# Rescheduling of the softmax and dense-gate stamping steps among the expert-picking units in the sample pass's `routing_and_gates`

A Trainium2 kernel in raw Bass, reviewed for correctness before it was run.

## The reference

~~~python
import math
import jax, jax.numpy as jnp
from jax import lax
import numpy as np
D_MODEL = 1024
BATCH = 1
SEQ = 256
DEPTH = 1
DEC_BATCH = 1
DEC_SEQ = 512
PAST_LEN = 128
GRID_W = 64
N_HEADS = 16
N_KV_HEADS = 4
HEAD_DIM = 64
ATTN_Q_WIDTH = N_HEADS * HEAD_DIM
ATTN_KV_WIDTH = N_KV_HEADS * HEAD_DIM
ROPE_THETA = 10000.0
Q_BLOCK = 128
SG_WIDTH = 1024
SG_GROUPS = 8
SG_GROUP_DIM = SG_WIDTH // SG_GROUPS
SG_CHUNK = 128
N_BRANCHES = 2
IN_SPLITS = (ATTN_Q_WIDTH,
             ATTN_Q_WIDTH + ATTN_KV_WIDTH,
             ATTN_Q_WIDTH + 2 * ATTN_KV_WIDTH,
             ATTN_Q_WIDTH + 2 * ATTN_KV_WIDTH + 2 * SG_WIDTH)
IN_WIDTH = ATTN_Q_WIDTH + 2 * ATTN_KV_WIDTH + 2 * SG_WIDTH + N_BRANCHES * D_MODEL
N_MEM = 256
XA_HEADS = 4
XA_HEAD_DIM = D_MODEL // XA_HEADS
PEER_HEADS = 8
PEER_N_KEYS = 128
PEER_N_EXPERTS = PEER_N_KEYS * PEER_N_KEYS
PEER_D_KEY = 256
PEER_HALF = PEER_D_KEY // 2
PEER_TOPK = 16
PEER_TOKEN_BLOCK = 128
EPS = 1e-6
kernel_name = 'hybrid_gqa_sgu_peer_encoder'
def rmsnorm(x, g):
    x32 = x.astype(jnp.float32)
    y = x32 * lax.rsqrt(jnp.mean(x32 * x32, axis=-1, keepdims=True) + EPS)
    return (y * g.astype(jnp.float32)).astype(x.dtype)
def axial_rope_tables(n_tokens):
    rows = n_tokens // GRID_W
    row_pos = jnp.repeat(jnp.arange(rows, dtype=jnp.float32), GRID_W)
    col_pos = jnp.tile(jnp.arange(GRID_W, dtype=jnp.float32), rows)
    n_freq = HEAD_DIM // 4
    inv_freq = ROPE_THETA ** (-jnp.arange(n_freq, dtype=jnp.float32) / n_freq)
    ang_r = row_pos[:, None] * inv_freq[None, :]
    ang_c = col_pos[:, None] * inv_freq[None, :]
    return jnp.cos(ang_r), jnp.sin(ang_r), jnp.cos(ang_c), jnp.sin(ang_c)
def _rotate(x, cos, sin):
    x1, x2 = jnp.split(x, 2, axis=-1)
    c = cos[None, :, None, :]
    s = sin[None, :, None, :]
    return jnp.concatenate([x1 * c - x2 * s, x2 * c + x1 * s], axis=-1)
def apply_axial_rope(x, cos_r, sin_r, cos_c, sin_c):
    x32 = x.astype(jnp.float32)
    xr, xc = jnp.split(x32, 2, axis=-1)
    out = jnp.concatenate([_rotate(xr, cos_r, sin_r), _rotate(xc, cos_c, sin_c)], axis=-1)
    return out.astype(x.dtype)
def block_attention(q, k, v):
    B, S = q.shape[0], q.shape[1]
    n_blk = S // Q_BLOCK
    grp = N_HEADS // N_KV_HEADS
    scale = 1.0 / math.sqrt(HEAD_DIM)
    qb = q.reshape(B, n_blk, Q_BLOCK, N_KV_HEADS, grp, HEAD_DIM).transpose(1, 0, 3, 4, 2, 5)
    def one_block(q_blk):
        s = jnp.einsum('bkgqd,bskd->bkgqs', q_blk, k).astype(jnp.float32) * scale
        p = jax.nn.softmax(s, axis=-1).astype(v.dtype)
        return jnp.einsum('bkgqs,bskd->bkgqd', p, v)
    o = lax.map(one_block, qb)
    return o.transpose(1, 0, 4, 2, 3, 5).reshape(B, S, ATTN_Q_WIDTH)
def spatial_gating(z, norm_g, w_s, b_s):
    B, S = z.shape[0], z.shape[1]
    u, v = jnp.split(z, 2, axis=-1)
    v = rmsnorm(v, norm_g)
    vc = v.reshape(B, S // SG_CHUNK, SG_CHUNK, SG_GROUPS, SG_GROUP_DIM)
    sv = jnp.einsum('gpq,bnqgc->bnpgc', w_s, vc) + b_s.T[:, :, None]
    return u * sv.reshape(B, S, SG_WIDTH)
def cross_attention(h, mem_n, wq, wkv, wo):
    B, S = h.shape[0], h.shape[1]
    M = mem_n.shape[1]
    q = (h @ wq).reshape(B, S, XA_HEADS, XA_HEAD_DIM)
    k, v = jnp.split(mem_n @ wkv, 2, axis=-1)
    k = k.reshape(B, M, XA_HEADS, XA_HEAD_DIM)
    v = v.reshape(B, M, XA_HEADS, XA_HEAD_DIM)
    s = jnp.einsum('bshd,bmhd->bhsm', q, k).astype(jnp.float32) * (1.0 / math.sqrt(XA_HEAD_DIM))
    p = jax.nn.softmax(s, axis=-1).astype(v.dtype)
    o = jnp.einsum('bhsm,bmhd->bshd', p, v).reshape(B, S, D_MODEL)
    return o @ wo
def peer_ffn(h, w_q, sub_k1, sub_k2, e_down, e_up):
    B, S, D = h.shape
    n_tok = B * S
    hb = h.reshape(n_tok // PEER_TOKEN_BLOCK, PEER_TOKEN_BLOCK, D)
    def one_block(xb):
        n = xb.shape[0]
        q = (xb @ w_q).reshape(n, PEER_HEADS, PEER_D_KEY)
        q1, q2 = jnp.split(q, 2, axis=-1)
        s1 = jnp.einsum('nhd,hkd->nhk', q1, sub_k1).astype(jnp.float32)
        s2 = jnp.einsum('nhd,hkd->nhk', q2, sub_k2).astype(jnp.float32)
        v1, i1 = lax.top_k(s1, PEER_TOPK)
        v2, i2 = lax.top_k(s2, PEER_TOPK)
        cand = (v1[..., :, None] + v2[..., None, :]).reshape(n, PEER_HEADS, PEER_TOPK * PEER_TOPK)
        top_s, top_c = lax.top_k(cand, PEER_TOPK)
        e1 = jnp.take_along_axis(i1, top_c // PEER_TOPK, axis=-1)
        e2 = jnp.take_along_axis(i2, top_c % PEER_TOPK, axis=-1)
        idx = e1 * PEER_N_KEYS + e2
        g = jax.nn.softmax(top_s, axis=-1).astype(xb.dtype)
        act = jax.nn.gelu(jnp.einsum('nhkd,nd->nhk', e_down[idx], xb))
        return jnp.einsum('nhk,nhkd->nd', g * act, e_up[idx])
    return lax.map(one_block, hb).reshape(B, S, D)
def encoder_layer(x, mem, norm_mix_g, w_in, q_norm_g, k_norm_g, sg_norm_g, sg_w, sg_b,
                  w_attn_o, w_sg_o, w_out, norm_xa_g, norm_mem_g, wq_xa, wkv_xa, wo_xa,
                  norm_ffn_g, w_peer_q, peer_k1, peer_k2, expert_down, expert_up):
    B, S = x.shape[0], x.shape[1]
    h = rmsnorm(x, norm_mix_g)
    proj = h @ w_in
    q, k, v, z_sg, gate_logits = jnp.split(proj, IN_SPLITS, axis=-1)
    q = rmsnorm(q.reshape(B, S, N_HEADS, HEAD_DIM), q_norm_g)
    k = rmsnorm(k.reshape(B, S, N_KV_HEADS, HEAD_DIM), k_norm_g)
    v = v.reshape(B, S, N_KV_HEADS, HEAD_DIM)
    cos_r, sin_r, cos_c, sin_c = axial_rope_tables(S)
    q = apply_axial_rope(q, cos_r, sin_r, cos_c, sin_c)
    k = apply_axial_rope(k, cos_r, sin_r, cos_c, sin_c)
    attn_branch = block_attention(q, k, v) @ w_attn_o
    sg_branch = spatial_gating(jax.nn.gelu(z_sg), sg_norm_g, sg_w, sg_b) @ w_sg_o
    g_attn, g_sg = jnp.split(jax.nn.sigmoid(gate_logits), N_BRANCHES, axis=-1)
    x = x + (g_attn * attn_branch + g_sg * sg_branch) @ w_out
    x = x + cross_attention(rmsnorm(x, norm_xa_g), rmsnorm(mem, norm_mem_g), wq_xa, wkv_xa, wo_xa)
    x = x + peer_ffn(rmsnorm(x, norm_ffn_g), w_peer_q, peer_k1, peer_k2, expert_down, expert_up)
    return x
def setup_inputs(seed: int = 0) -> dict:
    key = jax.random.key(seed)
    ks = jax.random.split(key, 32)
    f32 = jnp.float32
    def nrm(k, shape, scale):
        return jax.random.normal(k, shape, dtype=f32) * scale
    def gain(k, shape):
        return 1.0 + 0.02 * jax.random.normal(k, shape, dtype=f32)
    return {
        'x_prompt': nrm(ks[0], (BATCH, SEQ, D_MODEL), 1.0),
        'x_sample': nrm(ks[1], (DEC_BATCH, DEC_SEQ, D_MODEL), 1.0),
        'mem_prompt': nrm(ks[2], (BATCH, N_MEM, D_MODEL), 1.0),
        'mem_sample': nrm(ks[3], (DEC_BATCH, N_MEM, D_MODEL), 1.0),
        'norm_mix_g': gain(ks[4], (DEPTH, D_MODEL)),
        'w_in': nrm(ks[5], (DEPTH, D_MODEL, IN_WIDTH), D_MODEL ** -0.5),
        'q_norm_g': gain(ks[6], (DEPTH, HEAD_DIM)),
        'k_norm_g': gain(ks[7], (DEPTH, HEAD_DIM)),
        'sg_norm_g': gain(ks[8], (DEPTH, SG_WIDTH)),
        'sg_w': nrm(ks[9], (DEPTH, SG_GROUPS, SG_CHUNK, SG_CHUNK), 0.5 * SG_CHUNK ** -0.5),
        'sg_b': 1.0 + nrm(ks[10], (DEPTH, SG_GROUPS, SG_CHUNK), 0.1),
        'w_attn_o': nrm(ks[11], (DEPTH, ATTN_Q_WIDTH, D_MODEL), ATTN_Q_WIDTH ** -0.5),
        'w_sg_o': nrm(ks[12], (DEPTH, SG_WIDTH, D_MODEL), SG_WIDTH ** -0.5),
        'w_out': nrm(ks[13], (DEPTH, D_MODEL, D_MODEL), D_MODEL ** -0.5),
        'norm_xa_g': gain(ks[14], (DEPTH, D_MODEL)),
        'norm_mem_g': gain(ks[15], (DEPTH, D_MODEL)),
        'wq_xa': nrm(ks[16], (DEPTH, D_MODEL, D_MODEL), D_MODEL ** -0.5),
        'wkv_xa': nrm(ks[17], (DEPTH, D_MODEL, 2 * D_MODEL), D_MODEL ** -0.5),
        'wo_xa': nrm(ks[18], (DEPTH, D_MODEL, D_MODEL), D_MODEL ** -0.5),
        'norm_ffn_g': gain(ks[19], (DEPTH, D_MODEL)),
        'w_peer_q': nrm(ks[20], (DEPTH, D_MODEL, PEER_HEADS * PEER_D_KEY), D_MODEL ** -0.5),
        'peer_k1': nrm(ks[21], (DEPTH, PEER_HEADS, PEER_N_KEYS, PEER_HALF), PEER_HALF ** -0.5),
        'peer_k2': nrm(ks[22], (DEPTH, PEER_HEADS, PEER_N_KEYS, PEER_HALF), PEER_HALF ** -0.5),
        'expert_down': nrm(ks[23], (DEPTH, PEER_N_EXPERTS, D_MODEL), D_MODEL ** -0.5),
        'expert_up': nrm(ks[24], (DEPTH, PEER_N_EXPERTS, D_MODEL), 0.5),
        'final_norm_g': gain(ks[25], (D_MODEL,)),
    }
def reference(x_prompt, x_sample, mem_prompt, mem_sample, norm_mix_g, w_in, q_norm_g, k_norm_g,
              sg_norm_g, sg_w, sg_b, w_attn_o, w_sg_o, w_out, norm_xa_g, norm_mem_g, wq_xa, wkv_xa,
              wo_xa, norm_ffn_g, w_peer_q, peer_k1, peer_k2, expert_down, expert_up, final_norm_g):
    xp = x_prompt
    xs = x_sample
    for l in range(DEPTH):
        params = (norm_mix_g[l], w_in[l], q_norm_g[l], k_norm_g[l], sg_norm_g[l], sg_w[l], sg_b[l],
                  w_attn_o[l], w_sg_o[l], w_out[l], norm_xa_g[l], norm_mem_g[l], wq_xa[l], wkv_xa[l],
                  wo_xa[l], norm_ffn_g[l], w_peer_q[l], peer_k1[l], peer_k2[l], expert_down[l],
                  expert_up[l])
        xp = encoder_layer(xp, mem_prompt, *params)
        xs = encoder_layer(xs, mem_sample, *params)
    y_prompt = rmsnorm(xp, final_norm_g)
    y_sample = rmsnorm(xs, final_norm_g)
    return (y_prompt, y_sample)
_drawn_inputs = setup_inputs
def setup_inputs(seed=0):
    import zlib
    import numpy as np
    out = dict(_drawn_inputs(seed))
    spreads = {}
    factors = {'q_norm_g': 5.885,
     'k_norm_g': 6.486,
     'sg_norm_g': 3.93,
     'norm_xa_g': 5.134,
     'norm_mem_g': 4.058,
     'final_norm_g': 7.861,
     'norm_ffn_g': 5.814}
    for name, (base, spread) in spreads.items():
        noise = np.random.default_rng([zlib.crc32(name.encode()), seed]).standard_normal(out[name].shape)
        drawn = base * np.exp(spread * noise) if base else spread * noise
        out[name] = __import__('jax').numpy.asarray(drawn.astype(out[name].dtype))
    for name, factor in factors.items():
        out[name] = (out[name] * factor).astype(out[name].dtype)
    return out
~~~

## The kernel before

This version passed the check below.

Parts that the change does not touch are left out, as marked.

~~~python
from contextlib import ExitStack
import numpy as np
import concourse.bass as bass
from concourse import mybir
F32 = mybir.dt.float32
F32R = mybir.dt.float32r
I32 = mybir.dt.int32
BF16 = mybir.dt.bfloat16
U32 = mybir.dt.uint32
ALU = mybir.AluOpType
ACT = mybir.ActivationFunctionType
AX_X = mybir.AxisListType.X
P = 128
D = 1024
KB = D // P
CH = 512
HK = KB // 2
SAMPLE, PROMPT = 512, 256
NT = (SAMPLE + PROMPT) // P
TOK = NT * P
NH, NKV, HD = 16, 4, 64
MEM = 256
XH, XD = 4, 256
NM = MEM // P
G_SG = 8
PH, NK, TOPK = 8, 128, 16
NE = PH * TOPK
EPS = 1e-6
LOWEST = -3.4e38
ND = 3
NG = NT - ND
DENSE = ND * P
BW = 4
BB = 2 * BW
NBODY = NK // BB
WT = 32
NPR = PROMPT // P * NE
W_KV, W_Q, W_U, W_VS, W_GA, W_GS = 0, 1, 3, 5, 7, 9
W_AO, W_SO, W_OUT, W_XKV, W_XQ, W_XO, W_PQ, W_END = 11, 13, 15, 17, 21, 23, 25, 29
# ... lines 40 to 48 left out
PAIRED = [(cb // 2, (cb % 2) * 2 * P, cb % 2 == 0, cb, slice(0, 2 * P), 2 * (cb // 2) + 2) for cb in range(4)]
class Pool:
# ... lines 51 to 78 left out
    def sb(self, name, shape, dt=F32):
        return self.ctx.enter_context(self.nc.sbuf_tensor(Pool.unique(name), shape, dt))
    def sem(self, name):
        handle = self.nc.alloc_semaphore(name=Pool.unique(name))
        Pool.stage.append(handle)
        return handle
    def kept(self, name):
        return Pool.semaphores.enter_context(self.nc.semaphore(name))
class Rows:
    K = 6
# ... lines 89 to 95 left out
    def dve(self, dve, count):
        for r in range(self.done, min(self.done + count, self.end)):
# ... lines 98 to 101 left out
            self.done = r + 1
    def finish(self, dve):
        self.dve(dve, self.end)
    def pool(self, pool, upto=None):
# ... lines 106 to 265 left out
def mixer_inputs(nc, st, q, bg, x_in, T, Y, qT, kT, v_sb, lin, tr, A, U, GA, GS, ident, gains):
    NT, H = q.nt, q.h0
    Y = Y[:, q.t0:q.t0 + NT, :]
    Pool.next_stage()
    with ExitStack() as ctx:
# ... lines 271 to 280 left out
        STG = 3
# ... lines 282 to 287 left out
        NQ = 3 * NT
        NALL = 11 * NT
# ... lines 290 to 475 left out
def attention(nc, tag, bg, T, ident, lin, tr, units, heads, outs, width_of, scores_of, scale):
    Pool.next_stage()
    with ExitStack() as ctx:
        m = Pool(nc, ctx)
        KMAX = max(width_of(u) for u in units)
# ... lines 481 to 486 left out
        N = len(units)
# ... lines 488 to 709 left out
def mixer_outputs(nc, st, q, bg, T, Y, G, lin, A, U, GA, GS, ident):
    NT, H = q.nt, q.h0 + 2 * W_AO
    Y = Y[:, q.t0:q.t0 + NT, :]
    Pool.next_stage()
    with ExitStack() as ctx:
        m = Pool(nc, ctx)
        norm = Norm(nc, ctx, "sg", Y, NT)
        M = G[:, 0:NM, :]
# ... lines 718 to 721 left out
        RING = NT
# ... lines 723 to 733 left out
        NO = 2 * NT
# ... lines 735 to 843 left out
def cross_inputs(nc, st, q, bg, T, Y, G, keysT, vals, lin, A, ident, gains):
    NT, H = q.nt, q.h0 + 2 * W_XKV
    Y = Y[:, q.t0:q.t0 + NT, :]
    Pool.next_stage()
    with ExitStack() as ctx:
        m = Pool(nc, ctx)
        M = G[:, 0:NM, :]
# ... lines 851 to 909 left out
def cross_attention(nc, q, bg, T, G, keysT, vals, ident, lin, tr):
# ... lines 911 to 913 left out
    NB = XD // P
# ... lines 915 to 922 left out
def routing(nc, st, q, x_in, T, Y, G, H, E12, GATE, IDX, lin, tr, A, ident, gains):
# ... lines 924 to 927 left out
    with ExitStack() as ctx:
# ... lines 929 to 935 left out
        LOOK = 2 * 2 * TOPK
# ... lines 937 to 941 left out
        WIDE = 4
        SPLIT = WIDE * TOPK
        NC = SPLIT + (TOPK - WIDE) * WIDE
# ... lines 945 to 955 left out
        NPC = 4
        UNITS = NPC * NT
        with nc.Block() as block:
# ... lines 959 to 1020 left out
            def _(dve):
# ... lines 1022 to 1045 left out
                last.then_inc(h_done, 1)
                def pick_experts(r):
                    rows = []
                    if r < UNITS:
                        dve.wait_ge(s_copied, r + 1)
                        if r >= 2:
# ... lines 1052 to 1068 left out
                    for n, (v, i, src, rest) in enumerate(rows):
                        last = dve.max(v[:, 8:16], rest)
                        if n == 0 and r < UNITS:
                            last.then_inc(s_used, 1)
                    link(last)
# ... lines 1074 to 1101 left out
                for c in range(NPC):
                    if c >= 1:
                        for t in range(NT - 2):
                            pick_experts((c - 1) * NT + t)
                    st.split_lo(dve, H0 + 6 + 2 * c)
                    if c >= 1:
                        for t in range(NT - 2, NT):
                            pick_experts((c - 1) * NT + t)
                    st.split_lo(dve, H0 + 7 + 2 * c)
                for r in range((NPC - 1) * NT, UNITS + 1):
                    pick_experts(r)
                g = GATE.rearrange("p t (h j) -> p (t h) j", j=TOPK)
                dve.tensor_copy(gsum[:], g[:, :, 0]).then_inc(chain, 1)
# ... lines 1115 to 1120 left out
                link(dve.tensor_tensor(g, g, gsum[:].unsqueeze(2).broadcast_to((P, NT * PH, TOPK)), ALU.mult))
                dve.wait_ge(looked_up, UNITS)
                idx = IDX[:, 0:NPR].rearrange("p (s r) -> p s r", r=NT)
                link(*[dve.scalar_tensor_tensor(out=idx[:, :, r], in0=E12[:, r, 0, :], scalar=float(NK), in1=E12[:, r, 1, :],
# ... lines 1125 to 1127 left out
            def _(pool):
# ... lines 1129 to 1134 left out
                sums = 0
                for r in range(UNITS + 1):
                    u = r
                    if u < UNITS:
                        pool.wait_ge(halved, u + 1)
                        v = best[:, u % 2].rearrange("p (h s) a -> p h s a", s=2)
# ... lines 1141 to 1147 left out
                        pool.tensor_copy(id_b[:, u % 3], ids[:, u % 2]).then_inc(ids_read, 1)
                    u = r - 1
                    if u >= 0:
                        pool.wait_ge(marked, u + 1)
                        pool.wait_ge(ids_read, u + 1)
                        pv = pick[:, u % 2].rearrange("p a (s j) -> p s a j", s=4)
                        pool.tensor_tensor(pv, pv, id_b[:, u % 3].unsqueeze(3).broadcast_to((P, 4, TOPK, TOPK)),
                                           ALU.mult).then_inc(adding, 1)
                        for half in (8, 4, 2):
                            sums += 1
                            pool.wait_ge(adding, sums)
                            pool.tensor_tensor(pick[:, u % 2, 0:half], pick[:, u % 2, 0:half], pick[:, u % 2, half:2 * half],
                                               ALU.add).then_inc(adding, 1)
                        sums += 1
                        pool.wait_ge(adding, sums)
                        c, t = u // NT, u % NT
                        x = pick[:, u % 2].rearrange("p a (h s j) -> p a h s j", h=2, s=2)
                        pool.tensor_tensor(E12[:, t, :, 2 * c * TOPK:2 * (c + 1) * TOPK].rearrange("p s (h j) -> p h s j", h=2),
                                           x[:, 0], x[:, 1], ALU.add).then_inc(looked_up, 1)
def routing_and_gates(nc, st, q, bg, T, Y, G, H, E12, GATE, IDX, WD, lin, tr, A, ident, gains):
    NT, H0 = q.nt, q.h0 + 2 * W_XO
    tiles = slice(q.t0, q.t0 + NT)
    Y, E12, GATE = Y[:, tiles, :], E12[:, tiles], GATE[:, tiles, :]
    Pool.next_stage()
    with ExitStack() as ctx:
        m = Pool(nc, ctx)
        peer = m.sb("peer", [P, NK * WT])
        qT = peer[:, :4 * 4 * P].rearrange("p (b n) -> p b n", b=4)
        norm = Norm(nc, ctx, "ffn", Y, NT, peer[:, 0:D])
        pairs = m.sb("pairs", [P, ND, 3, P])
        row = pairs[:].rearrange("p t j n -> p (t j n)")[:, 0:D]
        turn = Turn(nc, ctx, "ffnt", G, T, lin, ident, gains[:, 3, :], NT)
        subk = peer[:, 4 * 4 * P:].rearrange("p (j k) -> p j k", k=NK)
        iota = m.sb("iota", [P, TOPK])
        LOOK = 2 * 2 * TOPK
        place = m.sb("place", [P, TOPK, LOOK], BF16)
        score_rows = [G[:].rearrange("p t (u j k) -> p (t u) j k", u=2, j=4),
                      bg.ring[:].rearrange("p t (u j k) -> p (t u) j k", u=2, j=4)]
        left = m.sb("left", [P, 4, NK])
        best, ids = m.sb("best", [P, 2, 4, TOPK]), m.sb("ids", [P, 2, 4, TOPK], U32)
        id_b = m.sb("id_b", [P, 3, 4, TOPK], BF16)
        WIDE = 4
        SPLIT = WIDE * TOPK
        NC = SPLIT + (TOPK - WIDE) * WIDE
        cand, cleft = m.sb("cand", [P, 2, 2, NC]), m.sb("cleft", [P, 2, NC])
        pos, shifted = m.sb("pos", [P, 2, TOPK], U32), m.sb("shifted", [P, 2, 2, TOPK], U32)
        part_b, start = m.sb("part_b", [P, 2, 2, TOPK], BF16), m.sb("start", [P, 2, TOPK])
        pick = m.sb("pick", [P, 2, TOPK, LOOK], BF16)
        gsum = m.sb("gsum", [P, NT * PH])
        small_in, chain, place_done = m.sem("rt_small_in"), m.sem("rt_chain"), m.sem("rt_place_done")
        halved, paired, ids_read, marked, looked_up, adding = (
            m.sem(f"rt_{x}") for x in ("halved", "paired", "ids_read", "marked", "looked_up", "adding"))
        keys = m.sb("keys", [P, NK])
        OCT = 8
        hot1 = bg.ring[:, 4:6].rearrange("p i (n e) -> p i n e", n=OCT)
        hot2 = st.hi[:, 0].rearrange("p k c -> p (k c)").rearrange("p (i n e) -> p i n e", i=2, n=OCT)
        stage = [x.rearrange("p (e t) -> p e t", t=WT) for x in (peer[:], st.raw[:].rearrange("p i k c -> p (i k c)"))]
        stored = [m.sem(f"dg_stored{i}") for i in range(2)]
        QUADS, OCTS, PER = P // 4, P // OCT, P // WT
        turned, copied, softened = (m.sem(f"dg_{x}") for x in ("turned", "copied", "softened"))
        stamped, gated, bank_free, bank_ready = (m.sem(f"dg_{x}") for x in ("stamped", "gated", "bank_free", "bank_ready"))
        o_x, o_q = Outputs(nc, ctx, "xo"), Outputs(nc, ctx, "pq")
        s_ready, s_copied, g_shift, g_exp, h_done = (
            m.sem(x) for x in ("s_ready", "s_copied", "g_shift", "g_exp", "h_done"))
        NPC = 4
        UNITS = NPC * NT
        GATHERED, DENSE_TILES = 0, (1, 2, 3)
        order = [(c, t) for c in range(NPC) for t in (1, 2)] + [(c, 3) for c in range(NPC)] + [(c, 0) for c in range(NPC)]
        scored = [(c, t) for c in range(NPC - 1) for t in range(NT)] + [(NPC - 1, t) for t in (1, 2, 3, 0)]
        ROUTED = [1 + max(u for u, x in enumerate(order) if x[1] == t) for t in (*DENSE_TILES, GATHERED)]
        PER_UNIT = 6
        AFTER = {2: 3 * PER_UNIT, 3: 7 * PER_UNIT}
        def scores_at(c, t):
            return score_rows[c // 2][:, c % 2 * NT + t]
        with nc.Block() as block:
            @block.sync
            def _(sp):
                st.load(sp, H0 + 2, H0 + 2 * (W_END - W_XO))
                def store(i, x):
                    n = i * PER + x
                    sp.wait_ge(bank_free, (WT // 4) * (n + 1))
                    sp.dma_start(WD[n], stage[x % 2]).then_inc(stored[x % 2], 16)
                for i in range(ND):
                    for x in range(PER):
                        store(i, x)
                for i in range(2):
                    sp.wait_ge(stored[i], 16 * ND * PER // 2)
            @block.tensor
            def _(pe):
                project_tokens(pe, st, H0, 2, T, range(NT), lin, o_x)
                def normed(n, end):
                    pe.wait_ge(norm.scaled, norm.base + end)
                    if n < NT:
                        pe.wait_ge(o_x.freed, NT + n + 1)
                turn.pe(pe, normed)
                turn.wait(pe)
                pe.wait_ge(small_in, 64)
                made = []
                def scores(c, t):
                    i = len(made)
                    made.append((c, t))
                    pe.wait_ge(o_q.freed, 4 * (c + 1))
                    if i >= 2:
                        pe.wait_ge(s_copied, i - 1)
                    for j in range(4):
                        last = pe.matmul(tr[:, i % 2, j * NK:(j + 1) * NK], qT[:, j, t * P:(t + 1) * P],
                                         subk[:, 4 * c + j, :], start=True, stop=True)
                    last.then_inc(s_ready, 1)
                def between(c, half, i):
                    if c >= 1 and half == 0 and i < NT:
                        scores(c - 1, i)
                project_features(pe, st, H0 + 4, NPC, T, q.features, lin, o_q, between)
                for t in (1, 2, 3, 0):
                    scores(NPC - 1, t)
                for i, t in enumerate(DENSE_TILES):
                    pe.wait_ge(softened, i + 1)
                    pe.wait_ge(looked_up, ROUTED[i])
                    if i >= 2:
                        pe.wait_ge(copied, i - 1)
                    for j in range(3):
                        src = GATE[:, t, :] if j == 2 else E12[:, t, j, :]
                        last = pe.transpose(lin[:, 4 + i % 2, j * P:(j + 1) * P], src, ident[:])
                    last.then_inc(turned, 1)
                    for x in range(QUADS):
                        n = i * QUADS + x
                        pe.wait_ge(gated, n // 2 + 1)
                        if n >= 4:
                            pe.wait_ge(bank_free, n - 3)
                        for k in range(4):
                            o, slot = x // 2 % 2, 4 * (x % 2) + k
                            last = pe.matmul(lin[:, n % 4, :].rearrange("p (e t) -> p t e", t=4)[:, k, :], hot2[:, o, slot, :].bitcast(F32),
                                             hot1[:, o, slot, :], start=True, stop=True, skip_group_check=True)
                        last.then_inc(bank_ready, 1)
            @block.scalar
            def _(act):
                st.split_hi(act, H0 + 2)
                act.wait_ge(o_x.ready, NT)
                st.split_hi(act, H0 + 3)
                st.split_hi(act, H0 + 4)
                norm.act(act, before=lambda t: act.wait_ge(o_x.freed, NT + t + 1))
                turn.act(act)
                st.split_hi(act, H0 + 5)
                def copy(c):
                    for x, t in enumerate(range(NT) if c < NPC - 1 else (1, 2, 3, 0)):
                        i = c * NT + x
                        act.wait_ge(s_ready, i + 1)
                        act.activation(scores_at(c, t).rearrange("p j k -> p (j k)"), tr[:, i % 2, :], ACT.Copy).then_inc(
                            s_copied, 1)
                for c in range(NPC):
                    if c == 1:
                        act.wait_ge(h_done, 1)
                    if c == 3:
                        act.wait_ge(bg.used, bg.end)
                    if c >= 1:
                        copy(c - 1)
                    st.split_hi(act, H0 + 6 + 2 * c)
                    for bank, col, _, cb, cols, need in q.features:
                        act.wait_ge(o_q.ready, 4 * c + need)
                        if c >= 1:
                            act.wait_ge(s_ready, NT * c)
                        act.activation(qT[:, cb, cols], lin[:, bank, col:col + q.n],
                                       ACT.Copy).then_inc(o_q.freed, 1)
                    st.split_hi(act, H0 + 7 + 2 * c)
                copy(NPC - 1)
                def soften(i):
                    t = (*DENSE_TILES, GATHERED)[i]
                    act.wait_ge(g_shift, i + 1)
                    act.activation(GATE[:, t, :], GATE[:, t, :], ACT.Exp).then_inc(g_exp, 1)
                def gate(i, r):
                    n = i * OCTS + r
                    act.wait_ge(stamped, n + 1)
                    for k in range(OCT):
                        col = OCT * r + k
                        last = act.activation(hot1[:, r % 2, k, :], hot1[:, r % 2, k, :], ACT.Copy,
                                              scale=pairs[:, i, 2, col:col + 1])
                    last.then_inc(gated, 1)
                def unload(i, x):
                    n, b = i * QUADS + x, x // (WT // 4)
                    s, t0 = b % 2, 4 * (x % (WT // 4))
                    if t0 == 0 and i * PER + b >= 2:
                        act.wait_ge(stored[s], 16 * ((i * PER + b) // 2))
                    act.wait_ge(bank_ready, n + 1)
                    act.activation(stage[s][:, :, t0:t0 + 4], lin[:, n % 4, :].rearrange("p (e t) -> p e t", t=4),
                                   ACT.Copy).then_inc(bank_free, 1)
                soften(0)
                soften(1)
                for i in range(ND):
                    act.wait_ge(turned, i + 1)
                    act.activation(pairs[:, i].rearrange("p j n -> p (j n)"), lin[:, 4 + i % 2, 0:3 * P], ACT.Copy).then_inc(
                        copied, 1)
                    act.wait_ge(copied, i + 1)
                    for r in range(OCTS + 1):
                        for late, n in AFTER.items():
                            if r < OCTS and i * OCTS + r == n:
                                soften(late)
                        if r < OCTS:
                            gate(i, r)
                        if r > 0:
                            unload(i, 2 * r - 2)
                            unload(i, 2 * r - 1)
            @block.vector
            def _(dve):
                links = 0
                def link(*instructions):
                    nonlocal links
                    for x in instructions:
                        x.then_inc(chain, 1)
                        links += 1
                    dve.wait_ge(chain, links)
                for c in range(2):
                    bg.dve(dve, 5)
                    st.split_lo(dve, H0 + 2 * c + 2)
                    for t in range(NT):
                        dve.wait_ge(o_x.ready, NT * c + t + 1)
                        cols = slice(c * CH, (c + 1) * CH)
                        dve.tensor_tensor(Y[:, t, cols], lin[:, t, :], Y[:, t, cols], ALU.add).then_inc(o_x.freed, 1)
                        if c == 1 and t >= 1:
                            norm.step(dve, t - 1, G)
                        if c == 0 and t < NT - 1:
                            bg.dve(dve, 1)
                    if c == 0:
                        st.split_lo(dve, H0 + 3)
                norm.step(dve, NT - 1, G)
                norm.step(dve, NT, G)
                turn.dve(dve)
                st.split_lo(dve, H0 + 5)
                dve.wait_ge(small_in, 64)
                dve.tensor_tensor(H[:, NG - 1, :], G[:, GATHERED, :], row, ALU.mult).then_inc(h_done, 1)
                def pick_experts(r, aside=lambda: None):
                    rows = []
                    if r < UNITS:
                        dve.wait_ge(s_copied, scored.index(order[r]) + 1)
                        sc = scores_at(*order[r])
                        if r >= 2:
                            dve.wait_ge(ids_read, r - 1)
                        rows += [(best[:, r % 2, j, :], ids[:, r % 2, j, :], sc[:, j, :], left[:, j, :])
                                 for j in range(4)]
                    ones = len(rows)
                    if r >= 1:
                        c, t = order[r - 1]
                        rows += [(GATE[:, t, (2 * c + h) * TOPK:(2 * c + h + 1) * TOPK], pos[:, h, :],
                                  cand[:, (r - 1) % 2, h, :], cleft[:, h, :]) for h in range(2)]
                    for n, (v, i, src, rest) in enumerate(rows):
                        if n == ones:
                            dve.wait_ge(paired, r)
                        last = dve.max(v[:, 0:8], src)
                    aside()
                    link(last)
                    for n, (v, i, src, rest) in enumerate(rows):
                        dve.max_index(i[:, 0:8], v[:, 0:8], src)
                        last = dve.match_replace(rest, v[:, 0:8], src, LOWEST)
                        if n == 2:
                            aside()
                    aside()
                    link(last)
                    for v, i, src, rest in rows:
                        last = dve.max(v[:, 8:16], rest)
                    aside()
                    link(last)
                    for n, (v, i, src, rest) in enumerate(rows):
                        last = dve.max_index(i[:, 8:16], v[:, 8:16], rest)
                        if n == ones - 1:
                            last.then_inc(halved, 1)
                    aside()
                    if len(rows) > ones:
                        link(last)
                    else:
                        dve.wait_ge(halved, r + 1)
                    if r >= 1:
                        u = r - 1
                        dve.tensor_scalar(shifted[:, 0], pos[:], 4, None, ALU.logical_shift_right)
                        link(dve.tensor_scalar(shifted[:, 1], pos[:], 2, None, ALU.logical_shift_right))
                        a_, b_ = part_b[:, :, 0, :], part_b[:, :, 1, :]
                        skip = SPLIT - WIDE * WIDE
                        link(dve.scalar_tensor_tensor(out=a_, in0=shifted[:, 1], scalar=float(-skip // WIDE),
                                                      in1=shifted[:, 0], op0=ALU.add, op1=ALU.max))
                        link(dve.tensor_scalar(start[:], a_, float(WIDE), float(skip), ALU.mult, ALU.add))
                        link(dve.scalar_tensor_tensor(out=start[:], in0=a_, scalar=float(TOPK), in1=start[:],
                                                      op0=ALU.mult, op1=ALU.min))
                        link(dve.scalar_tensor_tensor(out=b_, in0=pos[:], scalar=0.0, in1=start[:], op0=ALU.add,
                                                      op1=ALU.subtract))
                        if u == 0:
                            dve.wait_ge(place_done, 1)
                        if u >= 2:
                            dve.wait_ge(looked_up, u - 1)
                        dve.tensor_tensor(pick[:, u % 2], part_b[:].rearrange("p h s j -> p (h s j)").unsqueeze(1).broadcast_to(
                            (P, TOPK, LOOK)), place[:], ALU.is_equal).then_inc(marked, 1)
                        aside()
                        dve.wait_ge(marked, u + 1)
                def shift(i):
                    t = (*DENSE_TILES, GATHERED)[i]
                    v, top = GATE[:, t, :].rearrange("p (h j) -> p h j", j=TOPK), gsum[:, i * PH:(i + 1) * PH]
                    link(dve.tensor_copy(top, v[:, :, 0]))
                    dve.tensor_tensor(v, v, top.unsqueeze(2).broadcast_to((P, PH, TOPK)), ALU.subtract).then_inc(g_shift, 1)
                def finish(i):
                    t = (*DENSE_TILES, GATHERED)[i]
                    v, total = GATE[:, t, :].rearrange("p (h j) -> p h j", j=TOPK), gsum[:, i * PH:(i + 1) * PH]
                    dve.wait_ge(g_exp, i + 1)
                    link(dve.tensor_reduce(total, v, AX_X, ALU.add))
                    link(dve.reciprocal(total, total))
                    dve.tensor_tensor(v, v, total.unsqueeze(2).broadcast_to((P, PH, TOPK)), ALU.mult).then_inc(softened, 1)
                stamps = 0
                def stamp():
                    nonlocal stamps
                    n = stamps
                    i, r = n // OCTS, n % OCTS
                    stamps += 1
                    if r == 0:
                        dve.wait_ge(copied, i + 1)
                    if n >= 2:
                        dve.wait_ge(bank_ready, 2 * n - 2)
                    for hot, j in ((hot2, 1), (hot1, 0)):
                        last = dve.tensor_tensor(hot[:, r % 2], keys[:].unsqueeze(1).broadcast_to((P, OCT, NK)),
                                                 pairs[:, i, j, OCT * r:OCT * (r + 1)].unsqueeze(2).broadcast_to(
                                                     (P, OCT, NK)), ALU.is_equal)
                    last.then_inc(stamped, 1)
                bg.dve(dve, 6)
                st.split_lo(dve, H0 + 6)
                bg.dve(dve, 6)
                st.split_lo(dve, H0 + 7)
                bg.finish(dve)
                for c in range(1, NPC):
                    pick_experts(2 * c - 2)
                    if c < NPC - 1:
                        st.split_lo(dve, H0 + 6 + 2 * c)
                    pick_experts(2 * c - 1)
                    if c < NPC - 1:
                        st.split_lo(dve, H0 + 7 + 2 * c)
                for r in range(6, 9):
                    pick_experts(r)
                shift(0)
                shift(1)
                pick_experts(9)
                finish(0)
                finish(1)
                for r in range(10, UNITS + 1):
                    pick_experts(r, stamp)
                    if r == 12:
                        shift(2)
                    if r == 13:
                        finish(2)
                shift(3)
                while stamps < ND * OCTS:
                    stamp()
                finish(3)
                dve.wait_ge(softened, 4)
                dve.wait_ge(looked_up, UNITS)
                dve.scalar_tensor_tensor(out=IDX[:, NPR:], in0=E12[:, GATHERED, 0, :], scalar=float(NK),
                                         in1=E12[:, GATHERED, 1, :], op0=ALU.mult, op1=ALU.add)
            @block.gpsimd
            def _(pool):
                Pool.clear_spent(nc)
                for dst, src in ((row, A["ffn_row"].broadcast_to((P, D))),
                                 (subk, A["subk"]), (iota[:], A["iota"]), (keys[:], A["keys"])):
                    pool.dma_start(dst, src).then_inc(small_in, 16)
                pool.wait_ge(small_in, 64)
                pool.tensor_copy(place[:], iota[:].unsqueeze(2).broadcast_to((P, TOPK, LOOK))).then_inc(place_done, 1)
                bg.pool(pool, bg.end)
                sums = 0
                for r in range(UNITS + 1):
                    u = r
                    if u < UNITS:
                        pool.wait_ge(halved, u + 1)
                        v = best[:, u % 2].rearrange("p (h s) a -> p h s a", s=2)
                        for cols, aa, bb in ((slice(0, SPLIT), slice(0, WIDE), slice(0, TOPK)),
                                             (slice(SPLIT, NC), slice(WIDE, TOPK), slice(0, WIDE))):
                            shape = (P, 2, aa.stop - aa.start, bb.stop)
                            last = pool.tensor_tensor(cand[:, u % 2, :, cols].rearrange("p h (a b) -> p h a b", b=bb.stop),
                                                      v[:, :, 0, aa].unsqueeze(3).broadcast_to(shape),
                                                      v[:, :, 1, bb].unsqueeze(2).broadcast_to(shape), ALU.add)
                        last.then_inc(paired, 1)
                        pool.tensor_copy(id_b[:, u % 3], ids[:, u % 2]).then_inc(ids_read, 1)
                    u = r - 1
                    if u >= 0:
                        pool.wait_ge(marked, u + 1)
                        pool.wait_ge(ids_read, u + 1)
                        pv = pick[:, u % 2].rearrange("p a (s j) -> p s a j", s=4)
                        pool.tensor_tensor(pv, pv, id_b[:, u % 3].unsqueeze(3).broadcast_to((P, 4, TOPK, TOPK)),
                                           ALU.mult).then_inc(adding, 1)
                        for half in (8, 4, 2):
                            sums += 1
                            pool.wait_ge(adding, sums)
                            pool.tensor_tensor(pick[:, u % 2, 0:half], pick[:, u % 2, 0:half], pick[:, u % 2, half:2 * half],
                                               ALU.add).then_inc(adding, 1)
                        sums += 1
                        pool.wait_ge(adding, sums)
                        c, t = order[u]
                        x = pick[:, u % 2].rearrange("p a (h s j) -> p a h s j", h=2, s=2)
                        pool.tensor_tensor(E12[:, t, :, 2 * c * TOPK:2 * (c + 1) * TOPK].rearrange("p s (h j) -> p h s j", h=2),
                                           x[:, 0], x[:, 1], ALU.add).then_inc(looked_up, 1)
def experts(nc, T, Y, H, IDX, dots, GATE, WD, lin, tr, A):
    Pool.next_stage()
    with ExitStack() as ctx:
        m = Pool(nc, ctx)
        RAW = 4
        raw_d, raw_u = m.sb("raw_d", [P, RAW, KB, P]), m.sb("raw_u", [P, RAW, D])
        d_in, u_in = ([m.sem(f"ex_{x}_in{i}") for i in range(RAW)] for x in "du")
        rows = m.sb("rows", [P, 8, D])
        wd = m.sb("wd", [P, 2, DENSE // WT, BW, WT])
        d_hi, d_lo = m.sb("d_hi", [P, 2, KB, P], F32R), m.sb("d_lo", [P, 2, KB, P], F32R)
        u_hi, u_lo = m.sb("u_hi", [P, 2, D], F32R), m.sb("u_lo", [P, 2, D], F32R)
        gl = m.sb("gl", [P, 2, DENSE])
        c_hi, c_lo = m.sb("c_hi", [P, 2, DENSE], F32R), m.sb("c_lo", [P, 2, DENSE], F32R)
        RB = 4 * BB
        now, dots_now = m.sb("now", [P, 2, 8], I32), m.sb("dots_now", [P, RB])
        w_in = [m.sem(f"ex_w_in{i}") for i in range(2)]
        d_hid, d_lod, u_hid, u_lod, act_ready, gelued, weighted, c_hid, c_lod, up_done = (
            m.sem(f"ex_{x}") for x in ("d_hi", "d_lo", "u_hi", "u_lo", "act_ready", "gelued", "weighted", "c_hi",
                                       "c_lo", "up_done"))
        rows_in = [m.sem(f"ex_row_in{i}") for i in range(8)]
        rows_free, dots_done, coef_gelu, coef_done, now_done = (
            m.sem(f"ex_{x}") for x in ("rows_free", "dots_done", "coef_gelu", "coef_done", "now_done"))
        dense = slice((NG - PROMPT // P) * P, SAMPLE)
        SINGLE, MIXED, LAST = NPR // RB, (NPR + NE) // RB, NBODY - 1
        assert NPR + 2 * NE == RB * NBODY
# ... lines 1563 to 1579 left out
        with nc.Block() as block:
# ... lines 1581 to 1628 left out
            def _(pe):
# ... lines 1630 to 1637 left out
                def up(n, b, start, stop):
                    pe.wait_ge(c_lod, n + 1)
                    pe.wait_ge(u_lod, n + 1)
                    for t in range(ND):
                        ts = slice(t * P, (t + 1) * P)
                        for half in range(2):
# ... lines 1644 to 1689 left out
            def _(dve):
# ... lines 1691 to 1755 left out
                dve.wait_ge(up_done, NK)
                for t in range(ND):
                    y = Y[:, NG + t, :].rearrange("p (h f) -> p h f", h=2)
                    dve.tensor_tensor(y, lin[:, 2 * t:2 * t + 2, :], y, ALU.add)
# ... lines 1760 to 1785 left out
def layer(nc, A, outs):
    U, GA, GS = (nc.dram_tensor(x, (4, P, D), F32).ap() for x in ("u_rows", "attn_gate_rows", "sg_gate_rows"))
    WD = nc.dram_tensor("dense_gates", (DENSE // WT, P, NK, WT), F32).ap()
    passes = [Pass(0, 0, PROMPT // P), Pass(1, PROMPT // P, SAMPLE // P)]
    with ExitStack() as ctx:
        Pool.begin(ctx)
        m = Pool(nc, ctx)
        lin = ctx.enter_context(nc.psum_tensor("lin", [P, 6, CH], F32))
        tr = ctx.enter_context(nc.psum_tensor("tr", [P, 2, CH], F32))
        Y = m.sb("Y", [P, NT, D])
        GATE, IDX, H = m.sb("GATE", [P, NT, NE]), m.sb("IDX", [P, NPR + NE], I32), m.sb("H", [P, NG, D])
        dots = m.sb("dots", [P, NPR + NE])
        T = m.sb("T_hi", [P, KB, SAMPLE], F32R), m.sb("T_lo", [P, KB, SAMPLE], F32R)
        ident, E12 = m.sb("ident", [P, P]), m.sb("E12", [P, NT, 2, NE])
        x_in = [m.kept(f"x_in{t}") for t in range(NT)]
        with ExitStack() as c1:
# ... lines 1802 to 1805 left out
            G = n.sb("G", [P, 4, D])
# ... lines 1807 to 1837 left out
def kernel(**inputs):
# ... lines 1839 to 1863 left out
    A = {k: nc.dram_tensor(f"in_{k}", v.shape, mybir.dt.from_np(v.dtype), kind="ExternalInput").ap()
         for k, v in arrays.items()}
    outs = [nc.dram_tensor(f"out_{n}", (s, D), F32, kind="ExternalOutput").ap()
# ... lines 1867 to 1872 left out
~~~

## The change

The change starts dense-gate construction one routing unit earlier. The first dense tile's softmax runs as soon as its last unit is picked, and the second tile's softmax is folded into the start of the stamped range. Units 9 to 16 carry the one-hot stamps in the gaps of their dependent steps, so the separate tail loop of stamps goes away. ScalarE's `soften` calls move to match, with the gathered tile's exponential placed after all gating.

~~~diff
--- before.py
+++ after.py
@@ -1215,9 +1215,9 @@
         order = [(c, t) for c in range(NPC) for t in (1, 2)] + [(c, 3) for c in range(NPC)] + [(c, 0) for c in range(NPC)]
         scored = [(c, t) for c in range(NPC - 1) for t in range(NT)] + [(NPC - 1, t) for t in (1, 2, 3, 0)]
         ROUTED = [1 + max(u for u, x in enumerate(order) if x[1] == t) for t in (*DENSE_TILES, GATHERED)]
         PER_UNIT = 6
-        AFTER = {2: 3 * PER_UNIT, 3: 7 * PER_UNIT}
+        AFTER = {1: 2, 2: 4 * PER_UNIT}
         def scores_at(c, t):
             return score_rows[c // 2][:, c % 2 * NT + t]
         with nc.Block() as block:
             @block.sync
@@ -1329,9 +1329,8 @@
                     act.wait_ge(bank_ready, n + 1)
                     act.activation(stage[s][:, :, t0:t0 + 4], lin[:, n % 4, :].rearrange("p (e t) -> p e t", t=4),
                                    ACT.Copy).then_inc(bank_free, 1)
                 soften(0)
-                soften(1)
                 for i in range(ND):
                     act.wait_ge(turned, i + 1)
                     act.activation(pairs[:, i].rearrange("p j n -> p (j n)"), lin[:, 4 + i % 2, 0:3 * P], ACT.Copy).then_inc(
                         copied, 1)
@@ -1344,8 +1343,10 @@
                             gate(i, r)
                         if r > 0:
                             unload(i, 2 * r - 2)
                             unload(i, 2 * r - 1)
+                    if i == ND - 1:
+                        soften(3)
             @block.vector
             def _(dve):
                 links = 0
                 def link(*instructions):
@@ -1472,24 +1473,24 @@
                         st.split_lo(dve, H0 + 6 + 2 * c)
                     pick_experts(2 * c - 1)
                     if c < NPC - 1:
                         st.split_lo(dve, H0 + 7 + 2 * c)
-                for r in range(6, 9):
-                    pick_experts(r)
+                pick_experts(6)
+                pick_experts(7)
                 shift(0)
-                shift(1)
-                pick_experts(9)
+                pick_experts(8)
                 finish(0)
-                finish(1)
-                for r in range(10, UNITS + 1):
+                for r in range(9, UNITS + 1):
+                    if r == 9:
+                        shift(1)
                     pick_experts(r, stamp)
+                    if r == 9:
+                        finish(1)
                     if r == 12:
                         shift(2)
                     if r == 13:
                         finish(2)
                 shift(3)
-                while stamps < ND * OCTS:
-                    stamp()
                 finish(3)
                 dve.wait_ge(softened, 4)
                 dve.wait_ge(looked_up, UNITS)
                 dve.scalar_tensor_tensor(out=IDX[:, NPR:], in0=E12[:, GATHERED, 0, :], scalar=float(NK),
~~~

## The check

The check is the build for the chip, then a run in the instruction-level simulator with its race detector on. The run must end, and the outputs must be finite and agree with the reference within bounds. The ways it can end:

A. it passes
B. a data race: two accesses to the same memory (SBUF, PSUM or DRAM) that nothing orders, a PSUM bank conflict among them
C. a semaphore race: a wait that different increments can meet, or an increment or clear that is not ordered with a wait and can change what the wait sees
D. deadlock or hang: instructions wait on each other for ever, whether the build finds the cycle, the simulator stops, or the run times out
E. NaN or inf turns up in an output or on the way
F. wrong values: finite, but they differ from the reference by more than the check allows
G. a read of memory that was never written or still holds another tile's data, or an access out of bounds
H. the build refuses the kernel: no space, an operand or instruction that the hardware rules do not allow, or a check of the builder such as low-precision accumulation
I. the chip stops the program with an error

## The review, before the run

Sizes for the sample pass: `NT` = 4, `UNITS` = 16, `ND` = 3, `OCTS` = 16, `QUADS` = 32. There are 48 stamps and 48 gates to make, and 96 quads.

**GATE readiness before each `shift`.** In `order`, tile 1 ends at unit 6, tile 2 at unit 7, tile 3 at unit 11 and tile 0 at unit 15. `pick_experts(r)` finishes the gate values of unit r-1.
- `shift(0)` after `pick_experts(7)` is late enough.
- `shift(1)` before `pick_experts(9)`, `shift(2)` after 12 and `shift(3)` after 16 are also late enough.
- The last `max` into `v[:, 8:16]` is chained by `link(last)`. Safe.

**`g_shift` / `g_exp` / `softened`.** Each has one incrementing engine, and indices run 0, 1, 2, 3 on both sides. Tiles and `gsum` slices are disjoint, so moving the steps creates no unordered access.

**Softening inside the gate loop.**
- `soften(1)` runs before gate 2, and its `g_shift` ≥ 2 comes from `shift(1)`, which precedes every stamp.
- `soften(2)` runs before gate 24. Units 9 to 12 give stamps 0 to 23, and stamp 23 needs `bank_ready` ≥ 44, hence gates up to 21 only. DVE therefore reaches `shift(2)` without ScalarE passing gate 24. Safe.

**`copied` waits in `stamp`.**
- Stamp 0 needs `copied` ≥ 1, which needs `softened` ≥ 1 and `looked_up` ≥ 7. Both are available after `finish(0)` and unit 7.
- Stamp 16 falls in unit 11, after `finish(1)`.
- Stamp 32 falls in unit 14, after `finish(2)` and with `looked_up` ≥ 12 reachable. Safe.

**Reuse of buffers.**
- `hot1` and `hot2` slots are guarded by `dve.wait_ge(bank_ready, 2 * n - 2)`.
- `hot2` over `st.hi` is ordered through PE's `turned` and ScalarE's `copied`.
- `hot1` uses ring rows 4 and 5, while the scores use rows 0 to 3; `bg.finish(dve)` precedes it.
- `pairs` has one slice per tile, and `lin` banks 4 and 5 keep their `copied` guard. Safe.

**Number of stamps. This deserves the least trust.** The loop `while stamps < ND * OCTS: stamp()` is removed, so `pick_experts(r, stamp)` for r = 9 to 16 must supply all 48.
- The calls of `aside()` in one unit are: after the first `max` loop, at `if n == 2` inside the second loop, after that loop, after the third, after the fourth, and after `marked`. That is six.
- The call at `n == 2` needs at least three rows. For r < `UNITS` there are 4 + 2 = 6 rows.
- For r = 16 the branch `if r < UNITS` is skipped, so `rows` has two entries, n stops at 1, and the unit makes only five calls.
- The total is 7 × 6 + 5 = 47. The old loop made 6 × 6 + 5 = 41 and the `while` supplied the other 7.

The consequences follow from the code:
- ScalarE at `gate(2, 15)` has n = 47 and executes `act.wait_ge(stamped, n + 1)`, which needs 48. `stamped` stops at 47.
- `soften(3)` now comes after that whole loop, so `g_exp` stops at 3. DVE waits at `finish(3)` for 4.
- PE waits at quad 94 for `gated` ≥ 48.
- `bank_free` stops at 92, because `gate(2, 15)` precedes the unloads of quads 92 and 93. SP's last store wants 96.

No remaining instruction increments `stamped`, so nothing breaks the wait. The block cannot end, and no later stage runs.

**Numerics, shapes, dtypes.** No operand or shape changed. The stamp arithmetic and softmax are as before. No new allocation or uninitialised read appears.

**Earlier failure.** No race was found in the units before the stall; every moved access keeps its semaphore.

Chances: A 2%, B 1%, C 1%, D 94%, E 0.5%, F 0.5%, G 0.5%, H 0.3%, I 0.2%.

Forecast: D

## The result

The version deadlocked.

~~~text
DeadlockException: Deadlock detected!
simulate(): machine quiescent with 20 timeline(s) still parked — deadlock:
  core 0 I-12381: parked on SemWait { wait: SyncWait { sync_type: semaphore, id: 140, ant_name: Some("dg_bank_free"), wait_mode: sem_ge_imm, wait_value: Some(96), wait_reg: None }, receive_overhead_ns: 0 }
  core 0 I-13709: parked on SemWait { wait: SyncWait { sync_type: semaphore, id: 139, ant_name: Some("dg_gated"), wait_mode: sem_ge_imm, wait_value: Some(48), wait_reg: None }, receive_overhead_ns: 12 }
  core 0 I-14494: parked on SemWait { wait: SyncWait { sync_type: semaphore, id: 138, ant_name: Some("dg_stamped"), wait_mode: sem_ge_imm, wait_value: Some(48), wait_reg: None }, receive_overhead_ns: 8 }
  core 0 I-14495: parked on DeviceAcquire { device: Engine { engine: Activation, component: WAIT_STAGE }, role: OTHER, parts: DeviceParts { mask: 65535, mode: 0 } }
  core 0 I-14496: parked on DeviceAcquire { device: Engine { engine: Activation, component: WAIT_STAGE }, role: OTHER, parts: DeviceParts { mask: 65535, mode: 0 } }
  core 0 I-14497: parked on DeviceAcquire { device: Engine { engine: Activation, component: WAIT_STAGE }, role: OTHER, parts: DeviceParts { mask: 65535, mode: 0 } }
  core 0 I-14498: parked on DeviceAcquire { device: Engine { engine: Activation, component: WAIT_STAGE }, role: OTHER, parts: DeviceParts { mask: 65535, mode: 0 } }
  core 0 I-14499: parked on DeviceAcquire { device: Engine { engine: Activation, component: WAIT_STAGE }, role: OTHER, parts: DeviceParts { mask: 65535, mode: 0 } }
  core 0 I-14500: parked on DeviceAcquire { device: Engine { engine: Activation, component: WAIT_STAGE }, role: OTHER, parts: DeviceParts { mask: 65535, mode: 0 } }
  core 0 I-14501: parked on DeviceAcquire { device: Engine { engine: Activation, component: WAIT_STAGE }, role: OTHER, parts: DeviceParts { mask: 65535, mode: 0 } }
  core 0 I-14503: parked on DeviceAcquire { device: Engine { engine: Activation, component: WAIT_STAGE }, role: OTHER, parts: DeviceParts { mask: 65535, mode: 0 } }
  core 0 I-14511: parked on DeviceAcquire { device: Engine { engine: Activation, component: ISSUE_QUEUE }, role: OTHER, parts: DeviceParts { mask: 65535, mode: 0 } }
  core 0 I-15676: parked on SemWait { wait: SyncWait { sync_type: semaphore, id: 162, ant_name: Some("g_exp_2"), wait_mode: sem_ge_imm, wait_value: Some(4), wait_reg: None }, receive_overhead_ns: 7 }
  core 0 I-15678: parked on DeviceAcquire { device: Engine { engine: DVE, component: WAIT_STA
~~~

## The repair

A later version passed the same check. Against the failing version:

~~~diff
--- before.py
+++ after.py
@@ -1484,18 +1484,20 @@
                         shift(1)
                     pick_experts(r, stamp)
                     if r == 9:
                         finish(1)
                     if r == 12:
                         shift(2)
                     if r == 13:
                         finish(2)
                 shift(3)
+                while stamps < ND * OCTS:
+                    stamp()
                 finish(3)
                 dve.wait_ge(softened, 4)
                 dve.wait_ge(looked_up, UNITS)
                 dve.scalar_tensor_tensor(out=IDX[:, NPR:], in0=E12[:, GATHERED, 0, :], scalar=float(NK),
                                          in1=E12[:, GATHERED, 1, :], op0=ALU.mult, op1=ALU.add)
             @block.gpsimd
             def _(pool):
                 Pool.clear_spent(nc)
                 for dst, src in ((row, A["ffn_row"].broadcast_to((P, D))),
~~~

## Why

**Where the stamps come from.** ScalarE's `gate(i, r)` executes `act.wait_ge(stamped, n + 1)` for n = 0 to `ND * OCTS` - 1, which is 0 to 47. DVE must therefore increment `stamped` 48 times. The only increment is in `stamp()`. After the change, `stamp()` is reached only as `aside` in `pick_experts(r, stamp)` for r = 9 to `UNITS`, which is 16.

**The count.** `aside()` has six call sites in one unit, one of them conditional on the number of rows:

- `if n == 2: aside()` needs three entries in `rows`.
- Units 9 to 15 have 4 + 2 = 6 rows, so each makes six stamps, 42 in all.
- Unit 16 skips `if r < UNITS:`, so `rows` holds only the two candidate rows. n stops at 1, and the unit makes five stamps.

The total is 47. The version before made 6 × 6 + 5 = 41 stamps in units 10 to 16, and `while stamps < ND * OCTS:` made the other seven. The change started one unit earlier, which gains six, and dropped the loop that made seven.

**How the message follows.** In ScalarE's code, `gate(2, 15)` comes before that trip's unloads, before the unloads of the closing trip r = 16, and before `soften(3)`. In DVE's code, all 47 stamps and `shift(3)` come before `finish(3)`.

- ScalarE waits in `gate(2, 15)` for `dg_stamped` ≥ 48 and the count stays at 47. The other Activation entries, parked on WAIT_STAGE and ISSUE_QUEUE, are queued on that engine.
- DVE reaches `dve.wait_ge(g_exp, i + 1)` with i = 3. It waits for `g_exp_2` ≥ 4, which only `soften(3)` can supply, and `soften(3)` stands behind the blocked gate.
- PE has done quads 92 and 93 on 47 gates. At quad 94 it waits for `n // 2 + 1` = 48 on `dg_gated`.
- SP's last store has n = 11 and waits for 8 × 12 = 96 on `dg_bank_free`. Only 92 unloads have run.

The root is a missing increment: no remaining instruction raises `stamped`. DVE's wait is a consequence of it.

**The repair.** It adds one thing, `while stamps < ND * OCTS: stamp()`, between `shift(3)` and `finish(3)`. Here it makes exactly one stamp, n = 47. That stamp waits for `bank_ready` ≥ 2 × 47 - 2 = 92, and PE can make 94 on the 47 gates that come before it. It has no `copied` wait of its own, since r is 15; stamp 32 has already waited for `copied` ≥ 3. `gate(2, 15)` then proceeds, and so do PE's last two quads, the unloads and `soften(3)`. `soften(3)` finds `g_shift` at 4 because `shift(3)` came earlier. This cures the fault, since the missing work and its increment now exist.

The loop's position matters too. After `finish(3)` it would not help, because that wait needs `soften(3)`, which stands behind the gate that needs the stamp (not run).

**What is unrelated.** The earlier `shift(0)` and `finish(0)`, the moved `shift(1)` and `finish(1)`, the new `AFTER` table and `soften(3)` after the last gate all remain in the repaired version, which passed. The new place of `soften(3)` explains why DVE is parked on `g_exp_2` in the report, but it does not create the shortage.

**Not settled.** The tool text is cut off, so some of the 20 parked timelines are not shown. The parked instruction numbers are matched here to code by semaphore name and value only.

## On a chip

The fault would do harm on a chip: the 48th increment of `stamped` is never issued, so ScalarE's wait could not be met and the kernel would hang until the execution timeout. This rests on the code and on the Trainium skill's "Debugging Trainium Hangs", which lists an unsatisfiable set of semaphore waits among the causes of a hang; no chip run is shown.

## The review in hindsight

The review was right in both letter and cause. The step that decided it was counting what the callbacks supply without the removed loop: "The call at `n == 2` needs at least three rows", followed by "The total is 7 × 6 + 5 = 47". Taking six stamps for each of the eight units would have given 48, and the change would have looked exact.

The forecast wait values match the report: 48 on `stamped`, 48 on `gated`, 96 on `bank_free` and 4 on `g_exp`. The checks of the moved `shift`, `finish` and `soften` calls also hold up, since the repaired version keeps them all and passes. No real flaw is visible in the review.

## What to carry to other kernels

When a change removes a catch-up loop and relies on callbacks spread through a pipeline to produce a fixed number of items, count the callbacks trip by trip. Treat the first and last trips separately, because their shorter lists can skip a conditional call site. Compare the total with the largest value that any consumer waits for. A build-time loop that runs until the count is reached emits no instruction when the count is already met, and it makes up the difference when it is not. Check also that it stands before any wait that depends on the missing items.
